# A change to a kernel

A Trainium2 kernel in Tile. Each change is traced through the code before it is run; then its result is given, and at the end why.

## The inputs

From the reference program:

~~~python
D_MODEL = 2048
BATCH = 1
SEQ = 256
DEPTH = 1
D_MIX = D_MODEL
CONV_W = D_MIX // 2
CONV_GROUPS = 16
GLA_HEADS = 4
GLA_DV = D_MIX - CONV_W
HEAD_V = GLA_DV // GLA_HEADS
GLA_DK = GLA_DV // 2
HEAD_K = GLA_DK // GLA_HEADS
GATE_RANK = 16
GATE_TAU = 16
CHUNK = 64
CONV_K = 3
D_FF = 5632
EPS = 1e-6
D_IN = 3 * CONV_W + 2 * GLA_DK + 2 * GLA_DV + GATE_RANK
kernel_name = "hybrid_conv_gla_convffn_adaln"
_drawn_inputs = setup_inputs
def setup_inputs(seed: int = 0) -> dict:
    key = jax.random.key(seed)
    ks = jax.random.split(key, 20)
    n = jax.random.normal
    f = jnp.float32
    L = DEPTH
    return {
        "x": n(ks[0], (BATCH, SEQ, D_MODEL), f),
        "c": n(ks[1], (BATCH, D_MODEL), f),
        "w_mod": n(ks[2], (L, D_MODEL, 6 * D_MODEL), f) * (0.5 * D_MODEL ** -0.5),
        "b_mod": 0.01 * n(ks[3], (L, 6 * D_MODEL), f),
        "mix_pre_w": 1.0 + 0.05 * n(ks[4], (L, D_MODEL), f),
        "mix_post_w": 1.0 + 0.05 * n(ks[5], (L, D_MODEL), f),
        "w_in": n(ks[6], (L, D_MODEL, D_IN), f) * D_MODEL ** -0.5,
        "conv_w": n(ks[7], (L, CONV_K, CONV_W), f) * CONV_K ** -0.5,
        "gate_w2": n(ks[8], (L, GATE_RANK, GLA_DK), f) * GATE_RANK ** -0.5,
        "gate_b": 0.01 * n(ks[9], (L, GLA_DK), f),
        "gla_norm_w": 1.0 + 0.05 * n(ks[10], (L, HEAD_V), f),
        "w_out": n(ks[11], (L, D_MIX, D_MODEL), f) * D_MIX ** -0.5,
        "ffn_pre_w": 1.0 + 0.05 * n(ks[12], (L, D_MODEL), f),
        "ffn_post_w": 1.0 + 0.05 * n(ks[13], (L, D_MODEL), f),
        "w_up": n(ks[14], (L, D_MODEL, 2 * D_FF), f) * D_MODEL ** -0.5,
        "ffn_conv_w": n(ks[15], (L, CONV_K, 2 * D_FF), f) * CONV_K ** -0.5,
        "w_down": n(ks[16], (L, D_FF, D_MODEL), f) * D_FF ** -0.5,
    }
def setup_inputs(seed=0):
    import zlib
    import numpy as np
    out = dict(_drawn_inputs(seed))
    spreads = {}
    factors = {'b_mod': 3.431,
     'mix_post_w': 3.486,
     'gate_b': 8.0,
     'gla_norm_w': 7.809,
     'ffn_pre_w': 2.985,
     'ffn_post_w': 3.92}
    for name, (base, spread) in spreads.items():
        noise = np.random.default_rng([zlib.crc32(name.encode()), seed]).standard_normal(out[name].shape)
        drawn = base * np.exp(spread * noise) if base else spread * noise
        out[name] = __import__('jax').numpy.asarray(drawn.astype(out[name].dtype))
    for name, factor in factors.items():
        out[name] = (out[name] * factor).astype(out[name].dtype)
    return out
~~~

## The kernel

This version passes the check below.

~~~python
from contextlib import ExitStack
import concourse.bass as bass
from concourse import mybir
from concourse._compat import with_exitstack
F32 = mybir.dt.float32
F32R = mybir.dt.float32r
BF16 = mybir.dt.bfloat16
U8 = mybir.dt.uint8
AF = mybir.ActivationFunctionType
ALU = mybir.AluOpType
AX = mybir.AxisListType
P = 128
D = 2048
T = 256
KT = D // P
DFF = 5632
EPS = 1e-6
NMIX = 48
HEADS = 4
TAU = 16.0
QS = 128.0 ** -0.5
CHUNKS = (2, 4, 5, 5)
NMASK = 6
NBIG = 26
GEND = -3
FULL = (6, 10, 14)
NRAW = 4
NHI = 3
NLO = 2
NHF = 3
class Unit:
    def __init__(self, prep, low, mm, fin=()):
        self.prep, self.low, self.mm, self.fin = prep, low, mm, fin
        self.early, self.pre, self.mid, self.late = [], [], [], []
def spread(steps, units):
    places = [p for u in units for p in (u.early, u.mid)]
    for i, f in enumerate(steps):
        places[i * len(places) // len(steps)].append(f)
def drive(units):
    due = {}
    n = len(units)
    units[0].prep()
    units[0].low()
    units[1].prep()
    for i, u in enumerate(units):
        for f in u.early:
            f()
        if i + 2 < n:
            units[i + 2].prep()
        if i + 1 < n:
            units[i + 1].low()
        for f in u.pre:
            f()
        u.mm()
        for f in u.mid:
            f()
        for f in due.pop(i, ()):
            f()
        for f in u.late:
            f()
        for lag, f in enumerate(u.fin):
            due.setdefault(i + 1 + lag, []).append(f)
    for i in sorted(due):
        for f in due[i]:
            f()
@with_exitstack
def layer_kernel(ctx: ExitStack, tc, x, c, w_mod, b_mod, mix_pre_w, mix_post_w, w_in, conv_w, gate_w2, gate_b,
                 gla_norm_w, w_out, ffn_pre_w, ffn_post_w, w_up, ffn_conv_w, w_down, ident_in, masks_in, out):
    nc = tc.nc
    x, out = x[0], out[0]
    w_mod, w_in, w_out, w_up, w_down = w_mod[0], w_in[0], w_out[0], w_up[0], w_down[0]
    const = ctx.enter_context(tc.tile_pool(name="const", bufs=1))
    small = ctx.enter_context(tc.tile_pool(name="small", bufs=1))
    big = ctx.enter_context(tc.tile_pool(name="big", bufs=NBIG))
    wts = ctx.enter_context(tc.tile_pool(name="wts", bufs=2))
    psp = ctx.enter_context(tc.tile_pool(name="psp", bufs=8, space=bass.MemoryType.PSUM))
    uid = [0]
    def nm(s):
        uid[0] += 1
        return f"{s}_{uid[0]}"
    def slot(shape, dt=F32):
        return big.tile(shape, dt, tag="big", name=nm("big"))
    def bank(shape):
        return psp.tile(shape, F32, tag="ps", name=nm("ps"))
    def col(n, name, dt=F32):
        return const.tile([P, n], dt, tag=name, name=name)
    def raw_tile(shape):
        return wts.tile(shape, F32, tag="raw", name=nm("raw"), bufs=NRAW)
    def stt(o, a, s, b, op0=ALU.mult, op1=ALU.add):
        nc.vector.scalar_tensor_tensor(o, a, s, b, op0=op0, op1=op1)
    def high(raw, shape):
        hi = wts.tile(shape, F32R, tag="wh", name=nm("wh"), bufs=NHI)
        nc.scalar.copy(hi, raw)
        return hi
    def low(raw, hi, shape):
        lo = wts.tile(shape, F32R, tag="wl", name=nm("wl"), bufs=NLO)
        nc.vector.tensor_sub(lo, raw, hi.bitcast(F32))
        return lo
    c_sb = col(KT, "c_sb")
    nc.scalar.dma_start(c_sb, c.rearrange("b (p j) -> p (b j)", j=KT))
    c_act = col(KT, "c_act")
    nc.scalar.activation(c_act, c_sb, AF.Silu)
    ident = col(P, "ident")
    nc.scalar.dma_start(ident, ident_in)
    ones = col(P, "ones")
    nc.gpsimd.memset(ones, 1.0)
    eps_t = col(1, "eps_t")
    nc.gpsimd.memset(eps_t, EPS)
    xs = [[slot([P, 1024]) for _ in range(2)] for _ in range(2)]
    NSV = 58
    sv_r = const.tile([NSV, P], F32, tag="sv_r", name="sv_r")
    sv = col(NSV, "sv")
    def small_columns():
        ps = bank([P, NSV])
        nc.tensor.transpose(ps, sv_r, ident[:NSV, :NSV])
        nc.vector.tensor_copy(sv, ps)
    pre_c, fpre_c = sv[:, 0:16], sv[:, 16:32]
    def conv_c(k, o):
        return sv[:, 32 + k * 8 + o:33 + k * 8 + o]
    fcw = const.tile([P, 3, 88], F32, tag="fcw", name="fcw")
    def load_fcw():
        fr = slot([88, 3, P])
        nc.gpsimd.dma_start(fr, ffn_conv_w.rearrange("l k (o p) -> (l o) k p", p=P))
        ps = bank([P, 3, 88])
        for k in range(3):
            nc.tensor.transpose(ps[:, k, :], fr[:, k, :], ident[:88, :88])
        nc.scalar.copy(fcw, ps)
    gla = {}
    alr_w = const.tile([P, KT, 16], F32, tag="alr_w", name="alr_w")
    def load_small():
        nc.gpsimd.dma_start(sv_r[0:16, :], mix_pre_w.rearrange("l (o p) -> (l o) p", p=P))
        nc.gpsimd.dma_start(sv_r[16:32, :], ffn_pre_w.rearrange("l (o p) -> (l o) p", p=P))
        nc.gpsimd.dma_start(sv_r[32:56, :], conv_w.rearrange("l k (o p) -> (l k o) p", p=P))
        nc.gpsimd.dma_start(sv_r[56:58, :], gla_norm_w.rearrange("l (o p) -> (l o) p", p=P))
        nc.gpsimd.dma_start(alr_w, w_in[:, 6144:6160].rearrange("(k p) n -> p k n", p=P))
    def load_gate():
        gw = gla["w"] = slot([17, 512])
        nc.gpsimd.dma_start(gw[0:16, :], gate_w2[0])
        nc.gpsimd.dma_start(gw[16:17, :], gate_b)
    def load_x(t):
        for h in range(2):
            nc.sync.dma_start(xs[t][h], x[t * P:(t + 1) * P, h * 1024:(h + 1) * 1024])
    masks = const.tile([P, NMASK, P], U8, tag="masks", name="masks")
    def load_masks():
        masks_f = slot([P, NMASK, P])
        nc.gpsimd.dma_start(masks_f, masks_in)
        nc.vector.tensor_copy(masks, masks_f)
    reset = col(T, "reset")
    nc.gpsimd.memset(reset, 1.0)
    for i in range(4):
        nc.gpsimd.memset(reset[:, i * 64:i * 64 + 1], 0.0)
    w_mod_v = w_mod.rearrange("(p j) (s n) -> p j s n", j=KT, s=6)
    b_mod_v = b_mod.rearrange("l (s n) -> l s n", s=6)
    def mod_steps(s0, n, a, w, nj):
        accs, steps, cur = [], [], {}
        def step(j):
            if j == 0:
                if n * w <= 1024:
                    acc = slot([P, n, w])
                else:
                    acc = wts.tile([P, n, w], F32, tag="macc", name=nm("macc"), bufs=2)
                nc.gpsimd.memset(acc, 0.0)
                nc.gpsimd.dma_start(acc[0:1, :, :], b_mod_v[:, s0:s0 + n, a:a + w])
                cur["acc"] = acc
                accs.extend(acc[:, s, :] for s in range(n))
            if j % nj == 0:
                cur["r"] = raw_tile([P, nj, n, w])
                if nj == 1:
                    nc.sync.dma_start(cur["r"][:, 0, :, :], w_mod_v[:, j, s0:s0 + n, a:a + w])
                else:
                    for s in range(n):
                        nc.sync.dma_start(cur["r"][:, :, s, :], w_mod_v[:, j:j + nj, s0 + s, a:a + w])
            stt(cur["acc"], cur["r"][:, j % nj, :, :], c_act[:, j:j + 1], cur["acc"])
        return accs, [lambda j=j: step(j) for j in range(KT)]
    def mod_columns(accs, n, pre, tagname):
        ash = const.tile([P, 2 * n], F32, tag=tagname, name=nm("ash"))
        pss = []
        def products():
            for s in range(2):
                for i in range(n):
                    if i % 4 == 0:
                        pss.append((s, i, min(4, n - i), bank([P, 4, P])))
                    nc.tensor.matmul(pss[-1][3][:, i % 4, :], accs[s][:, i * P:(i + 1) * P], ones,
                                     start=True, stop=True)
        def columns():
            for s, i, m, ps in pss:
                d = ash[:, s * n + i:s * n + i + m]
                if s == 0:
                    nc.vector.tensor_copy(d, ps[:, :m, 0])
                else:
                    stt(d, ps[:, :m, 0], 1.0, pre[:, i:i + m], ALU.add, ALU.mult)
        return ash, products, columns
    def mod_rows(accs, post):
        res = []
        for h in range(2):
            g = slot([P, 1024])
            nc.gpsimd.dma_start(g, post[:, h * 1024:(h + 1) * 1024].rearrange("a n -> (a n)").partition_broadcast(P))
            for q in range(2):
                ps = bank([P, 512])
                s = slice(q * 512, (q + 1) * 512)
                nc.tensor.matmul(ps, ones, accs[0][:, h * 1024 + q * 512:h * 1024 + (q + 1) * 512],
                                 start=True, stop=True)
                nc.vector.tensor_mul(g[:, s], ps, g[:, s])
            res.append(g)
        return res
    def rstd_of(ss, n, name):
        s1 = small.tile([P, 1], F32, tag=name + "s", name=nm(name))
        nc.vector.tensor_reduce(s1, ss[:, :n], AX.X, ALU.add)
        r = small.tile([P, 1], F32, tag=name + "r", name=nm(name))
        nc.scalar.activation(r, s1, AF.Sqrt, bias=eps_t, scale=1.0 / D)
        nc.vector.reciprocal(r, r)
        return r
    def warm_sqrt():
        w = small.tile([P, 1], F32, tag="warm", name=nm("warm"))
        nc.scalar.activation(w, eps_t, AF.Sqrt)
    def square_sum(src, dst):
        jk = wts.tile([P, 512], BF16, tag="junk", name=nm("junk"), bufs=1)
        nc.scalar.activation(jk[:, :src.shape[-1]], src, AF.Square, accum_out=dst)
    def norm_diag(t, name):
        ss = small.tile([P, 4], F32, tag=name + "ss", name=nm(name))
        for h in range(4):
            square_sum(xs[t][h // 2][:, (h % 2) * 512:(h % 2 + 1) * 512], ss[:, h:h + 1])
        r = rstd_of(ss, 4, name)
        dg = small.tile([P, P], F32, tag=f"diag{t}", name=nm(name))
        nc.vector.tensor_scalar_mul(dg, ident, r)
        return dg
    def turn_norm(diags, kts):
        ps = bank([P, 2, T])
        for i, k in enumerate(kts):
            for t in range(2):
                nc.tensor.matmul(ps[:, i, t * P:(t + 1) * P],
                                 xs[t][k // 8][:, (k % 8) * P:(k % 8 + 1) * P], diags[t], start=True, stop=True)
        return ps
    def modulate(ps, kts, ash, n, base, hf):
        for i, k in enumerate(kts):
            b = k - base
            nc.scalar.activation(hf[:, i, :], ps[:, i, :], AF.Identity,
                                 bias=ash[:, b:b + 1], scale=ash[:, n + b:n + b + 1])
    def act_high(kts, hf, hts):
        j, i0, m = kts[0] // 2, kts[0] % 2, len(kts)
        if j not in hts:
            hts[j] = slot([P, 2, 2, T], F32R)
        d, src = hts[j][:, i0:i0 + m, :, :], hf[:, :m, :]
        nc.scalar.copy(d[:, :, 0, :], src)
        return d, src
    def act_low(d, src):
        nc.vector.tensor_sub(d[:, :, 1, :], src, d[:, :, 0, :].bitcast(F32))
    def hf_tile():
        return wts.tile([P, 2, T], F32, tag="hf", name=nm("hf"), bufs=NHF)
    def act_split(dst, src):
        nc.scalar.copy(dst[:, :, 0, :], src)
        nc.vector.tensor_sub(dst[:, :, 1, :], src, dst[:, :, 0, :].bitcast(F32))
    def pairs(a, b):
        res = []
        while a < b:
            e = min(b, a - a % 2 + 2)
            res.append(tuple(range(a, e)))
            a = e
        return res
    bounds = [0]
    for n in CHUNKS:
        bounds.append(bounds[-1] + n)
    names = ("cb0", "cb1", "cc0", "cc1", "cx0", "cx1", "q", "k", "v0", "v1", "r0", "r1")
    proj = {}
    alr = const.tile([17, T], F32, tag="alr", name="alr")
    nc.gpsimd.memset(alr, 1.0)
    hts, h32 = {}, {}
    hf0 = slot([P, CHUNKS[0], T])
    def evac(ci, pair, ps):
        name = names[pair // 2]
        if name not in proj:
            proj[name] = slot([P, 4, T])
        dst = proj[name][:, (pair % 2) * 2:(pair % 2) * 2 + 2, :]
        if ci == 0:
            nc.scalar.activation(dst, ps, AF.Copy, scale=QS if name == "q" else 1.0)
        elif name == "q":
            stt(dst, ps, QS, dst)
        else:
            nc.vector.tensor_add(dst, dst, ps)
    def modulate_chunk(ci, ash):
        k0, k1 = bounds[ci], bounds[ci + 1]
        kept = []
        def first():
            for kts in pairs(k0, k1):
                ps = turn_norm(dg1, kts)
                hf = hf0 if ci == 0 else hf_tile()
                modulate(ps, kts, ash, CHUNKS[ci], k0, hf)
                for i, k in enumerate(kts):
                    h32.setdefault(ci, {})[k] = hf[:, i, :]
                kept.append((kts, hf, act_high(kts, hf, hts) if ci else None))
        def second():
            ps = bank([P, T])
            for kts, hf, parts in kept:
                for i, k in enumerate(kts):
                    nc.tensor.matmul(ps[:16, :], alr_w[:, k, :], hf[:, i, :], start=(k == k0), stop=(k == k1 - 1))
                if parts:
                    act_low(*parts)
            if ci == 0:
                nc.vector.tensor_copy(alr[:16, :], ps[:16, :])
            else:
                nc.vector.tensor_add(alr[:16, :], alr[:16, :], ps[:16, :])
        return first, second
    def in_units(ci):
        k0, n = bounds[ci], CHUNKS[ci]
        if n <= 4:
            groups = [tuple(range(g, g + 4)) for g in list(range(24, 48, 4)) + list(range(0, 24, 4))]
        else:
            groups = [tuple(range(g, g + 3)) for g in (24, 27, 30, 33)] + [(36, 37), (38, 39)]
            for o, m in ((0, 3), (3, 3), (6, 2)):
                groups += [tuple(range(g + o, g + o + m)) for g in (8, 16, 0)]
            groups += [(40, 41, 42), (43, 44, 45), (46, 47)]
        banks = {}
        def unit(tiles, plain):
            m = len(tiles)
            cur = {}
            def prep():
                r = raw_tile([P, n, m * P])
                nc.sync.dma_start(r, w_in[k0 * P:(k0 + n) * P, tiles[0] * P:(tiles[-1] + 1) * P]
                                  .rearrange("(k p) n -> p k n", p=P))
                cur["w"] = (r,) if plain else (high(r, [P, n, m * P]),)
                cur["r"] = r
            def lows():
                if not plain:
                    cur["w"] += (low(cur["r"], cur["w"][0], [P, n, m * P]),)
            def mm():
                w = cur["w"]
                for o, nt in enumerate(tiles):
                    if nt // 2 not in banks:
                        banks[nt // 2] = bank([P, 2, T])
                    ps = banks[nt // 2][:, nt % 2, :]
                    cs = slice(o * P, (o + 1) * P)
                    for kk in range(n):
                        k = k0 + kk
                        st, sp = kk == 0, kk == n - 1
                        if plain:
                            nc.tensor.matmul(ps, w[0][:, kk, cs], h32[ci][k], start=st, stop=sp)
                        else:
                            ht = hts[k // 2]
                            nc.tensor.matmul(ps, w[0][:, kk, cs], ht[:, k % 2, 0, :], start=st, stop=False)
                            nc.tensor.matmul(ps, w[0][:, kk, cs], ht[:, k % 2, 1, :], start=False, stop=False)
                            nc.tensor.matmul(ps, w[1][:, kk, cs], ht[:, k % 2, 0, :], start=False, stop=sp)
            def fin():
                for nt in tiles:
                    if nt % 2 == 1:
                        evac(ci, nt // 2, banks[nt // 2])
            return Unit(prep, lows, mm, [fin])
        return [unit(g, ci == 0 or (ci == len(CHUNKS) - 1 and i in FULL)) for i, g in enumerate(groups)]
    mts = {}
    def conv_pair(i):
        s = slice((i % 2) * 2, (i % 2) * 2 + 2)
        def first():
            cb, cc, cx = (proj[n + str(i // 2)][:, s, :] for n in ("cb", "cc", "cx"))
            nc.vector.tensor_mul(cc, cc, cx)
            for j in range(2):
                nc.scalar.activation(cx[:, j, :], cc[:, j, :], AF.Copy, scale=conv_c(2, 2 * i + j))
            for tap, d in ((1, 1), (0, 2)):
                for j in range(2):
                    stt(cx[:, j, d:], cc[:, j, :T - d], conv_c(tap, 2 * i + j), cx[:, j, d:])
            nc.vector.tensor_mul(cb, cb, cx)
            mts[i] = slot([P, 2, 2, T], F32R)
            nc.scalar.copy(mts[i][:, :, 0, :], cb)
        def second():
            cb = proj["cb" + str(i // 2)][:, s, :]
            nc.vector.tensor_sub(mts[i][:, :, 1, :], cb, mts[i][:, :, 0, :].bitcast(F32))
        return first, second
    flat = lambda a: a.rearrange("p h t -> p (h t)")
    halves = lambda a, w: flat(a).rearrange("p (n a w) -> p n a w", a=2, w=w)
    def gla_gate0():
        b = gla["b"] = slot([P, HEADS, T])
        gla["qk"] = [(slot([P, HEADS, T]), slot([P, HEADS, T])) for _ in range(2)]
        qb, kb = gla["qk"][0]
        pss = []
        for hh in range(2):
            ps = bank([P, 2, T])
            for i in range(2):
                h = hh * 2 + i
                nc.tensor.matmul(ps[:, i, :], gla["w"][:, h * P:(h + 1) * P], alr, start=True, stop=True)
            pss.append(ps)
        gla["z"] = pss
    def gla_gate1():
        qb, kb = gla["qk"][0]
        for hh, ps in enumerate(gla["z"]):
            nc.scalar.activation(qb[:, hh * 2:hh * 2 + 2, :], ps, AF.Abs)
        nc.scalar.activation(kb, qb, AF.Exp, scale=-1.0)
        nc.scalar.activation(qb, kb, AF.Ln, bias=ones[:, 0:1])
    def gla_gate2():
        b, (qb, kb) = gla["b"], gla["qk"][0]
        for hh, ps in enumerate(gla["z"]):
            hs = slice(hh * 2, hh * 2 + 2)
            stt(kb[:, hs, :], ps, 0.0, qb[:, hs, :], ALU.min, ALU.subtract)
        for h in range(HEADS):
            nc.vector.tensor_tensor_scan(b[:, h, :], reset, kb[:, h, :], 0.0, ALU.mult, ALU.add)
        q2, k2 = gla["qk"][1]
        nc.gpsimd.memset(q2, 0.0)
        nc.gpsimd.memset(k2, 0.0)
    def gla_v(t):
        v = gla.setdefault("v", {})
        v[t] = slot([P, 1024])
        for g in range(2):
            ps = bank([P, 4, P])
            for i in range(4):
                nc.tensor.transpose(ps[:, i, :], proj[f"v{g}"][:, i, t * P:(t + 1) * P], ident)
            nc.scalar.copy(v[t][:, g * 512:(g + 1) * 512], ps)
    def gla_s():
        sa = slot([P, 2, HEADS, P])
        gla["s"] = [sa[:, 0, :, :], slot([P, HEADS, P]), sa[:, 1, :, :]]
        nc.gpsimd.memset(sa, 0.0)
    def gla_scores(kb, qb, jt, it):
        ps = bank([P, HEADS, P])
        for h in range(HEADS):
            nc.tensor.matmul(ps[:, h, :], kb[:, h, jt * P:(jt + 1) * P], qb[:, h, it * P:(it + 1) * P],
                             start=True, stop=True)
        return ps
    def mask_of(i):
        return masks[:, i:i + 1, :].to_broadcast([P, HEADS, P])
    def gla_level(lv):
        w = 1 << max(lv, 0)
        pss = []
        def tensors():
            return (gla["b"], *gla["qk"][lv % 2], proj["q"], proj["k"])
        def diff():
            b, qb, kb, q, k = tensors()
            if lv == 0:
                return
            if lv < 6:
                v3 = lambda a: flat(a).rearrange("p (n m) -> p n m", m=2 * w)
                r = halves(b, w)[:, :, 0, w - 1:w].to_broadcast([P, 512 // w, 2 * w])
                nc.vector.tensor_sub(v3(qb), v3(b), r)
            elif lv == 6:
                bl, kl = halves(b, w), halves(kb, w)
                r = bl[:, :, 0, w - 1:w].to_broadcast([P, 8, w])
                nc.vector.tensor_sub(kl[:, :, 0, :], bl[:, :, 0, :], r)
            else:
                r0, r1, r2 = (b[:, :, i:i + 1].to_broadcast([P, HEADS, 64]) for i in (63, 127, 191))
                nc.vector.tensor_sub(kb[:, :, 64:128], b[:, :, 64:128], r1)
                nc.vector.tensor_sub(kb[:, :, 0:64], b[:, :, 0:64], r0)
                nc.vector.tensor_sub(kb[:, :, 0:64], kb[:, :, 0:64], r1)
                nc.vector.tensor_add(qb[:, :, 192:256], b[:, :, 192:256], r2)
        def decay():
            b, qb, kb, q, k = tensors()
            if lv == 0:
                r = halves(b, 1)
                nc.vector.tensor_sub(halves(qb, 1)[:, :, 1, :], r[:, :, 1, :], r[:, :, 0, :])
                nc.scalar.activation(halves(qb, 1)[:, :, 1, :], halves(qb, 1)[:, :, 1, :], AF.Exp, scale=1.0 / TAU)
            elif lv < 6:
                nc.scalar.activation(halves(kb, w)[:, :, 0, :], halves(qb, w)[:, :, 0, :], AF.Exp, scale=-1.0 / TAU)
                nc.scalar.activation(halves(qb, w)[:, :, 1, :], halves(qb, w)[:, :, 1, :], AF.Exp, scale=1.0 / TAU)
            elif lv == 6:
                kl = halves(kb, w)[:, :, 0, :]
                nc.scalar.activation(kl, kl, AF.Exp, scale=-1.0 / TAU)
                nc.scalar.activation(halves(qb, w)[:, :, 1, :], halves(b, w)[:, :, 1, :], AF.Exp, scale=1.0 / TAU)
            else:
                nc.scalar.activation(kb[:, :, 0:128], kb[:, :, 0:128], AF.Exp, scale=-1.0 / TAU)
                nc.scalar.activation(qb[:, :, 128:192], b[:, :, 128:192], AF.Exp, scale=1.0 / TAU)
                nc.scalar.activation(qb[:, :, 192:256], qb[:, :, 192:256], AF.Exp, scale=1.0 / TAU)
        def mult():
            b, qb, kb, q, k = tensors()
            for o, a, i in ((kb, k, 0), (qb, q, 1)):
                if lv == 0 and i == 0:
                    continue
                d = halves(o, w)[:, :, i, :]
                nc.vector.tensor_mul(d, d, halves(a, w)[:, :, i, :])
        def products():
            b, qb, kb, q, k = tensors()
            if lv == -1:
                pss.extend(gla_scores(k, q, t, t) for t in range(2))
            elif lv == 7:
                pss.append(gla_scores(kb, qb, 0, 1))
            else:
                pss.extend(gla_scores(k if lv == 0 else kb, qb, t, t) for t in range(2))
        def put():
            s = gla["s"]
            if lv == 7:
                nc.scalar.copy(s[1], pss[0])
                return
            for t, ps in enumerate(pss):
                if lv >= 4:
                    for j0 in range(0, P, 2 * w):
                        nc.scalar.copy(s[2 * t][j0:j0 + w, :, j0 + w:j0 + 2 * w], ps[j0:j0 + w, :, j0 + w:j0 + 2 * w])
                else:
                    nc.vector.copy_predicated(s[2 * t], mask_of(lv + 1), ps)
        return diff, decay, mult, products, put
    def gla_out():
        st = {}
        def outputs():
            v, s = gla["v"], gla["s"]
            st["ss"] = small.tile([P, 2 * HEADS], F32, tag="gss", name="gss")
            st["ps"] = []
            for t in range(2):
                for g in range(2):
                    ps = bank([P, 2, 256])
                    for i in range(2):
                        h = g * 2 + i
                        hs = slice(h * 256, (h + 1) * 256)
                        if t == 0:
                            nc.tensor.matmul(ps[:, i, :], s[0][:, h, :], v[0][:, hs], start=True, stop=True)
                        else:
                            nc.tensor.matmul(ps[:, i, :], s[1][:, h, :], v[0][:, hs], start=True, stop=False)
                            nc.tensor.matmul(ps[:, i, :], s[2][:, h, :], v[1][:, hs], start=False, stop=True)
                    st["ps"].append(ps)
        def norms():
            ss = st["ss"]
            for t in range(2):
                for h in range(HEADS):
                    square_sum(st["ps"][2 * t + h // 2][:, h % 2, :], ss[:, t * 4 + h:t * 4 + h + 1])
            rs = small.tile([P, 2 * HEADS], F32, tag="grs", name="grs")
            nc.scalar.activation(rs, ss, AF.Sqrt, bias=eps_t, scale=1.0 / 256)
            nc.vector.reciprocal(rs, rs)
            st["rs"] = rs
        def scaled():
            rs = st["rs"]
            st["o"] = []
            for t in range(2):
                o = slot([P, 4, 256])
                for h in range(HEADS):
                    nc.scalar.activation(o[:, h, :], st["ps"][2 * t + h // 2][:, h % 2, :], AF.Copy,
                                         scale=rs[:, t * 4 + h:t * 4 + h + 1])
                st["o"].append(o)
        def turn(e2):
            st[e2] = ps = bank([P, 2, T])
            for i in range(2):
                for t in range(2):
                    nc.tensor.transpose(ps[:, i, t * P:(t + 1) * P], st["o"][t][:, e2, i * P:(i + 1) * P], ident)
        def gate(e2):
            r = proj[f"r{e2 // 2}"][:, (e2 % 2) * 2:(e2 % 2) * 2 + 2, :]
            for i in range(2):
                stt(r[:, i, :], st[e2][:, i, :], sv[:, 56 + i:57 + i], r[:, i, :], ALU.mult, ALU.mult)
            mts[4 + e2] = slot([P, 2, 2, T], F32R)
            act_split(mts[4 + e2], r)
        return outputs, norms, scaled, turn, gate
    def gate_silu(g):
        nc.scalar.activation(proj[f"r{g}"], proj[f"r{g}"], AF.Silu)
    ssy = [small.tile([P, 4], F32, tag=f"ssy{t}", name=f"ssy{t}") for t in range(2)]
    zs = [[None, None], [None, None]]
    gpw = []
    def z_part(t, n, ps):
        if zs[t][n // 2] is None:
            zs[t][n // 2] = slot([P, 1024])
        cs = slice((n % 2) * 512, (n % 2 + 1) * 512)
        square_sum(ps, ssy[t][:, n:n + 1])
        nc.vector.tensor_mul(zs[t][n // 2][:, cs], ps, gpw[n // 2][:, cs])
    def dense(ps, a, i, t, w, kk, ns, st, sp):
        ts_ = slice(t * P, (t + 1) * P)
        nc.tensor.matmul(ps, a[:, i, 0, ts_], w[0][:, kk, ns], start=st, stop=False)
        nc.tensor.matmul(ps, a[:, i, 0, ts_], w[1][:, kk, ns], start=False, stop=False)
        nc.tensor.matmul(ps, a[:, i, 1, ts_], w[0][:, kk, ns], start=False, stop=sp)
    def out_units(nh):
        pss, ws = {}, {}
        def block(k, t):
            for n in range(2):
                dense(pss[t, n], mts[k // 2], k % 2, t, ws[k // 2], k % 2, slice(n * 512, (n + 1) * 512),
                      k == 0, k == 15)
        def unit(k2):
            cur = {}
            def prep():
                r = raw_tile([P, 2, 1024])
                nc.sync.dma_start(r, w_out[k2 * 256:(k2 + 1) * 256, nh * 1024:(nh + 1) * 1024]
                                  .rearrange("(k p) n -> p k n", p=P))
                cur["w"] = (high(r, [P, 2, 1024]),)
                cur["r"] = r
            def lows():
                cur["w"] += (low(cur["r"], cur["w"][0], [P, 2, 1024]),)
            def mm():
                if not pss:
                    pss.update({(t, n): bank([P, 512]) for t in range(2) for n in range(2)})
                ws[k2] = cur["w"]
                todo = [(2 * k2, 0), (2 * k2, 1), (2 * k2 + 1, 0), (2 * k2 + 1, 1)]
                if k2 == 6:
                    todo = [(12, 0), (13, 0)]
                elif k2 == 7:
                    todo = [(14, 0), (15, 0), (12, 1), (13, 1), (14, 1), (15, 1)]
                for k, t in todo:
                    block(k, t)
            def fin():
                for t in range(2):
                    for n in range(2):
                        z_part(t, nh * 2 + n, pss[t, n])
            return Unit(prep, lows, mm, [fin] if k2 == 7 else [])
        return [unit(k2) for k2 in range(8)]
    h2 = {}
    gs = [None] * 11
    part = {}
    def ffn_stages(og, mode, pss):
        gi, val = og % 11, og >= 11
        ch = og * 4 if not val else 44 + gi * 4
        st = {}
        def taps(o0):
            for tap, d in ((1, 1), (0, 2)):
                for o in range(o0, o0 + 2):
                    stt(st["c"][:, o, d:], st["u"][o][:, :T - d], fcw[:, tap, ch + o:ch + o + 1], st["c"][:, o, d:])
        def first():
            if mode == "part":
                part[og] = slot([P, 4, T])
                for o in range(4):
                    nc.scalar.copy(part[og][:, o, :], pss[o])
                return
            st["u"] = pss
            if mode == "rest":
                st["u"] = [part[og][:, o, :] for o in range(4)]
                for u, ps in zip(st["u"], pss):
                    nc.vector.tensor_add(u, u, ps)
            st["c"] = slot([P, 4, T])
            if not val:
                gs[gi] = st["c"]
            for o in range(4):
                nc.scalar.activation(st["c"][:, o, :], st["u"][o], AF.Copy, scale=fcw[:, 2, ch + o:ch + o + 1])
            if mode == "all":
                taps(0)
        def second():
            if mode == "rest":
                taps(0)
            taps(2)
        def third():
            if val:
                nc.vector.tensor_mul(gs[gi], gs[gi], st["c"])
            else:
                nc.scalar.activation(st["c"], st["c"], AF.Silu)
        def both():
            first()
            second()
        return [first] if mode == "part" else [both, third] if og == 21 else [first, second, third]
    def up_units(og, ks, mode):
        c0 = og * 512 if og < 11 else DFF + (og - 11) * 512
        pss = []
        def unit(k0):
            cur = {}
            def prep():
                r = raw_tile([P, 4, 512])
                nc.sync.dma_start(r, w_up[k0 * P:(k0 + 4) * P, c0:c0 + 512].rearrange("(k p) n -> p k n", p=P))
                cur["w"] = (high(r, [P, 4, 512]),)
                cur["r"] = r
            def lows():
                cur["w"] += (low(cur["r"], cur["w"][0], [P, 4, 512]),)
            def mm():
                wh, wl = cur["w"]
                if k0 == ks[0]:
                    pss.extend(bank([P, T]) for _ in range(4))
                for kk in range(4):
                    k = k0 + kk
                    ht = h2[k // 2]
                    st, sp = (k == ks[0]), (k == ks[-1])
                    for o in range(4):
                        cs = slice(o * P, (o + 1) * P)
                        nc.tensor.matmul(pss[o], wh[:, kk, cs], ht[:, k % 2, 0, :], start=st, stop=False)
                        nc.tensor.matmul(pss[o], wh[:, kk, cs], ht[:, k % 2, 1, :], start=False, stop=False)
                        nc.tensor.matmul(pss[o], wl[:, kk, cs], ht[:, k % 2, 0, :], start=False, stop=sp)
            return Unit(prep, lows, mm, ffn_stages(og, mode, pss) if k0 + 4 > ks[-1] else [])
        return [unit(k0) for k0 in range(ks[0], ks[-1], 4)]
    NK = DFF // P
    LASTK = 4
    down = {"ps": {}}
    gts = {}
    def finish_row(t):
        r = rstd_of(ssy[t], 4, f"rz{t}")
        for h in range(2):
            stt(xs[t][h], zs[t][h], r, xs[t][h])
            nc.sync.dma_start(out[t * P:(t + 1) * P, h * 1024:(h + 1) * 1024], xs[t][h])
    def down_unit(k):
        cur = {}
        def prep():
            r = raw_tile([P, 2048])
            nc.sync.dma_start(r, w_down[k * P:(k + 1) * P, :])
            r3 = r.rearrange("p (k n) -> p k n", k=1)
            cur["r"] = r3
            if k < NK - LASTK:
                cur["w"] = (high(r3, [P, 1, 2048]),)
            else:
                down[k] = ([], [])
                for h in range(2):
                    hi = slot([P, 1, 1024], F32R)
                    nc.scalar.copy(hi, r3[:, :, h * 1024:(h + 1) * 1024])
                    down[k][0].append(hi)
            if k % 2 == 0:
                gts[k // 2] = slot([P, 2, 2, T], F32R)
                nc.scalar.copy(gts[k // 2][:, :, 0, :], gs[k // 4][:, k % 4:k % 4 + 2, :])
        def lows():
            if k < NK - LASTK:
                cur["w"] += (low(cur["r"], cur["w"][0], [P, 1, 2048]),)
            else:
                for h in range(2):
                    lo = slot([P, 1, 1024], F32R)
                    nc.vector.tensor_sub(lo, cur["r"][:, :, h * 1024:(h + 1) * 1024], down[k][0][h].bitcast(F32))
                    down[k][1].append(lo)
            if k % 2 == 0:
                g = gts[k // 2]
                nc.vector.tensor_sub(g[:, :, 1, :], gs[k // 4][:, k % 4:k % 4 + 2, :], g[:, :, 0, :].bitcast(F32))
        def mm():
            if k < NK - LASTK:
                down[k] = cur["w"]
                todo = {0: [(0, 0)], 1: [(1, 0), (0, 1), (1, 1)]}.get(k, [(k, 0), (k, 1)])
                for kk, t in todo:
                    for n in range(4):
                        if kk == 0:
                            down["ps"][t, n] = bank([P, 512])
                        dense(down["ps"][t, n], gts[kk // 2], kk % 2, t, down[kk], 0,
                              slice(n * 512, (n + 1) * 512), kk == 0, False)
            elif k == NK - 1:
                for t in range(2):
                    for n in range(4):
                        for kl in range(NK - LASTK, NK):
                            his, los = down[kl]
                            dense(down["ps"][t, n], gts[kl // 2], kl % 2, t, (his[n // 2], los[n // 2]), 0,
                                  slice((n % 2) * 512, (n % 2 + 1) * 512), False, kl == NK - 1)
        def fin():
            for t in range(2):
                zs[t][0] = zs[t][1] = None
            for t in range(2):
                for n in range(4):
                    z_part(t, n, down["ps"][t, n])
                finish_row(t)
        return Unit(prep, lows, mm, [fin] if k == NK - 1 else [])
    accs, steps = mod_steps(0, 2, bounds[0] * P, CHUNKS[0] * P, 4)
    dg1 = []
    for j, f in enumerate(steps):
        f()
        if j in (0, 4):
            load_x(j // 4)
        if j == 0:
            load_small()
        if j in (7, 11):
            dg1.append(norm_diag(j // 4 - 1, f"n1{j // 4 - 1}"))
    small_columns()
    ash, products, columns = mod_columns(accs, CHUNKS[0], pre_c[:, :CHUNKS[0]], "ash0")
    products()
    columns()
    for f in modulate_chunk(0, ash):
        f()
    chunks = [in_units(ci) for ci in range(len(CHUNKS))]
    outs = [out_units(nh) for nh in range(2)]
    owait = outs[0] + outs[1]
    allin = [u for c in chunks for u in c] + owait
    ends = []
    for c in chunks:
        ends.append((ends[-1] if ends else 0) + len(c))
    at = 0
    for ci in range(1, len(CHUNKS)):
        n, us = CHUNKS[ci], chunks[ci - 1]
        st = {}
        st["accs"], steps = mod_steps(0, 2, bounds[ci] * P, n * P, 2 if n <= 4 else 1)
        spread(steps, allin[at:ends[ci - 1] - 3])
        at = ends[ci - 1] - 3
        def cols(ci=ci, n=n, st=st):
            st["ash"], products, st["columns"] = mod_columns(st["accs"], n, pre_c[:, bounds[ci]:bounds[ci + 1]], f"ash{ci}")
            products()
        def mod0(ci=ci, st=st):
            st["columns"]()
            st["m"] = modulate_chunk(ci, st["ash"])
            st["m"][0]()
        us[-2].early.append(cols)
        us[-2].late.append(mod0)
        us[-1].mid.append(lambda st=st: st["m"][1]())
    tail = chunks[-1] + owait
    gacc, gsteps = mod_steps(2, 1, 0, 2048, 1)
    spread(gsteps, allin[at:ends[-1] + GEND])
    owait[max(GEND + 1, 4)].late.append(lambda: gpw.extend(mod_rows(gacc, mix_post_w)))
    f1, fsteps = mod_steps(3, 2, 0, 1024, 1)
    spread(fsteps, allin[ends[-1] + GEND:-3])
    st_f = {}
    def f_columns(i, accs):
        st_f[i], products, columns = mod_columns(accs, 8, fpre_c[:, i * 8:i * 8 + 8], f"ashf{i}")
        products()
        columns()
    chunks[1][0].late.append(load_gate)
    chunks[1][0].late.append(load_masks)
    tail[0].late.append(gla_gate0)
    tail[1].early.append(gla_gate1)
    tail[1].late.append(gla_gate2)
    levels = [-1, 0, 1, 2, 3, 4, 5, 6, 7]
    tail[3].late.append(gla_s)
    tail[7].late.append(lambda: gla_v(0))
    tail[8].late.append(lambda: gla_v(1))
    G0 = 3
    for i, lv in enumerate(levels):
        diff, decay, mult, products, put = gla_level(lv)
        if lv >= 0:
            tail[G0 + i].late.append(diff)
            tail[G0 + i + 1].early.append(decay)
            tail[G0 + i + 1].late.append(mult)
        tail[G0 + i + 2].early.append(products)
        tail[G0 + i + 2].late.append(put)
    outputs, norms, scaled, turn, gate = gla_out()
    GO = G0 + len(levels) + 3
    tail[GO].early.append(outputs)
    tail[GO].late.append(norms)
    tail[GO + 1].early.append(scaled)
    tail[17].late.append(lambda: gate_silu(0))
    tail[18].late.append(lambda: gate_silu(1))
    for e in range(4):
        tail[18 + e // 2].late.append(lambda e=e: gate(e))
    for e in range(4):
        tail[17 + e // 2].late.append(lambda e=e: turn(e))
    for i, u in enumerate((9, 12, 13, 15)):
        c1, c2 = conv_pair(i)
        tail[u].late.append(c1)
        tail[u + 1].late.append(c2)
    owait[8].late.append(warm_sqrt)
    owait[9].late.append(load_fcw)
    A = [0, 11, 1, 12, 2, 13, 3, 14, 4, 15]
    s1 = [u for og in A for u in up_units(og, range(8), "part")]
    rest = [[u for og in (g, g + 11) for u in up_units(og, range(8, 16), "rest")] for g in range(5)]
    full = [[u for og in (g, g + 11) for u in up_units(og, range(16), "all")] for g in range(5, 11)]
    s2 = []
    for i in range(6):
        s2 += (rest[i] if i < 5 else []) + full[i]
    def second_norm():
        owait[-1].fin[0]()
        owait[-1].fin = []
        f_columns(0, f1)
        dg2 = []
        for t in range(2):
            ry = rstd_of(ssy[t], 4, f"ry{t}")
            for q in range(4):
                s = slice((q % 2) * 512, (q % 2 + 1) * 512)
                stt(xs[t][q // 2][:, s], zs[t][q // 2][:, s], ry, xs[t][q // 2][:, s])
            dg2.append(norm_diag(t, f"n2{t}"))
        st_f["dg"] = dg2
        norm_part(0, dg2)
    def norm_part(i, dg2):
        for k in range(i * 8, i * 8 + 8, 2):
            hf = hf_tile()
            modulate(turn_norm(dg2, (k, k + 1)), (k, k + 1), st_f[i], 8, i * 8, hf)
            act_low(*act_high((k, k + 1), hf, h2))
    s1[0].pre.append(second_norm)
    f2, fsteps2 = mod_steps(3, 2, 1024, 1024, 1)
    spread(fsteps2, s1[:-2])
    def rest_norm():
        f_columns(1, f2)
        norm_part(1, st_f["dg"])
    s1[-1].pre.append(rest_norm)
    gacc2, gsteps2 = mod_steps(5, 1, 0, 2048, 1)
    spread(gsteps2, s2[4:60])
    def rows2():
        gpw[:] = mod_rows(gacc2, ffn_post_w)
    s2[61].late.append(rows2)
    downs = [down_unit(k) for k in range(NK)]
    downs[4].late.append(warm_sqrt)
    drive([u for c in chunks for u in c] + owait + s1 + s2 + downs)
_INS = ['x', 'c', 'w_mod', 'b_mod', 'mix_pre_w', 'mix_post_w', 'w_in', 'conv_w', 'gate_w2', 'gate_b', 'gla_norm_w',
        'w_out', 'ffn_pre_w', 'ffn_post_w', 'w_up', 'ffn_conv_w', 'w_down']
_OUTS = [((1, 256, 2048), 'float32')]
def _constants():
    import numpy as np
    j = np.arange(P)[:, None]
    i = np.arange(P)[None, :]
    masks = np.zeros((P, NMASK, P), np.float32)
    masks[:, 0] = i == j
    for lv in range(NMASK - 1):
        w = 1 << lv
        m = (i // (2 * w) == j // (2 * w)) & (i // w % 2 == 1) & (j // w % 2 == 0)
        masks[:, lv + 1] = m
    return {"ident": np.eye(P, dtype=np.float32), "masks": masks}
def build(nc, tc_args=None, arrays=None):
    import concourse.tile as _tile
    args = []
    for name, a in arrays.items():
        args.append(nc.dram_tensor(f"in_{name}_dram", a.shape, mybir.dt.from_np(a.dtype), kind="ExternalInput").ap())
    for i, (shape, dtype) in enumerate(_OUTS):
        args.append(nc.dram_tensor(f"out_{i}_dram", shape, getattr(mybir.dt, dtype), kind="ExternalOutput").ap())
    with _tile.TileContext(nc, **(tc_args or {})) as tc:
        with tc.manual_schedule():
            layer_kernel(tc, *args)
def kernel(**inputs):
    import numpy as np
    import concourse.bacc as bacc
    from concourse.bass_utils import run_bass_kernel_spmd
    arrays = {name: np.ascontiguousarray(inputs[name]) for name in _INS}
    arrays.update(_constants())
    nc = bacc.Bacc("TRN2", target_bir_lowering=False, num_devices=1)
    build(nc, None, arrays)
    r = run_bass_kernel_spmd(nc, [{f"in_{n}_dram": a for n, a in arrays.items()}], core_ids=[0])
    return r.results[0]["out_0_dram"]
~~~

## The check

Each version is built for the chip and then run in the instruction-level simulator with its race detector on. The run must end, and the outputs must be finite and agree with the reference within bounds. A version can fail by a data race, a semaphore race, a deadlock, NaN or inf, wrong values, a read of memory that it has not written, or a refusal by the build. The simulator fills memory that was never written with NaN and refuses most reads of bytes that still belong to an earlier tile. Tile gives a tile its slot at its first write; tiles of one tag take their slots in the order in which the code first writes them, while other ready work may be reordered; a deadlock over slots is found when the kernel is built.

## Change 1, to the kernel above

~~~diff
--- before.py
+++ after.py
@@ -21,10 +21,12 @@
 QS = 128.0 ** -0.5
 CHUNKS = (2, 4, 5, 5)
 NMASK = 6
-NBIG = 26
-GEND = -3
+XRE = 10
+NA = 10
+NBIG = 23
+MODS = (9, 20, 35, 54, 73)
 FULL = (6, 10, 14)
-NRAW = 4
+NRAW = 5
 NHI = 3
 NLO = 2
 NHF = 3
@@ -106,7 +108,7 @@
     nc.gpsimd.memset(ones, 1.0)
     eps_t = col(1, "eps_t")
     nc.gpsimd.memset(eps_t, EPS)
-    xs = [[slot([P, 1024]) for _ in range(2)] for _ in range(2)]
+    xs = [[None, None], [None, None]]
     NSV = 58
     sv_r = const.tile([NSV, P], F32, tag="sv_r", name="sv_r")
     sv = col(NSV, "sv")
@@ -139,6 +141,7 @@
         nc.gpsimd.dma_start(gw[16:17, :], gate_b)
     def load_x(t):
         for h in range(2):
+            xs[t][h] = slot([P, 1024])
             nc.sync.dma_start(xs[t][h], x[t * P:(t + 1) * P, h * 1024:(h + 1) * 1024])
     masks = const.tile([P, NMASK, P], U8, tag="masks", name="masks")
     def load_masks():
@@ -190,10 +193,8 @@
                 else:
                     stt(d, ps[:, :m, 0], 1.0, pre[:, i:i + m], ALU.add, ALU.mult)
         return ash, products, columns
-    def mod_rows(accs, post):
-        res = []
-        for h in range(2):
-            g = slot([P, 1024])
+    def mod_rows(accs, post, parts):
+        for h, g in enumerate(parts):
             nc.gpsimd.dma_start(g, post[:, h * 1024:(h + 1) * 1024].rearrange("a n -> (a n)").partition_broadcast(P))
             for q in range(2):
                 ps = bank([P, 512])
@@ -201,8 +202,7 @@
                 nc.tensor.matmul(ps, ones, accs[0][:, h * 1024 + q * 512:h * 1024 + (q + 1) * 512],
                                  start=True, stop=True)
                 nc.vector.tensor_mul(g[:, s], ps, g[:, s])
-            res.append(g)
-        return res
+        return parts
     def rstd_of(ss, n, name):
         s1 = small.tile([P, 1], F32, tag=name + "s", name=nm(name))
         nc.vector.tensor_reduce(s1, ss[:, :n], AX.X, ALU.add)
@@ -647,7 +647,7 @@
             return Unit(prep, lows, mm, ffn_stages(og, mode, pss) if k0 + 4 > ks[-1] else [])
         return [unit(k0) for k0 in range(ks[0], ks[-1], 4)]
     NK = DFF // P
-    LASTK = 4
+    LASTK = 3
     down = {"ps": {}}
     gts = {}
     def finish_row(t):
@@ -737,8 +737,8 @@
         n, us = CHUNKS[ci], chunks[ci - 1]
         st = {}
         st["accs"], steps = mod_steps(0, 2, bounds[ci] * P, n * P, 2 if n <= 4 else 1)
-        spread(steps, allin[at:ends[ci - 1] - 3])
-        at = ends[ci - 1] - 3
+        spread(steps, allin[at:MODS[ci - 1]])
+        at = MODS[ci - 1]
         def cols(ci=ci, n=n, st=st):
             st["ash"], products, st["columns"] = mod_columns(st["accs"], n, pre_c[:, bounds[ci]:bounds[ci + 1]], f"ash{ci}")
             products()
@@ -751,10 +751,10 @@
         us[-1].mid.append(lambda st=st: st["m"][1]())
     tail = chunks[-1] + owait
     gacc, gsteps = mod_steps(2, 1, 0, 2048, 1)
-    spread(gsteps, allin[at:ends[-1] + GEND])
-    owait[max(GEND + 1, 4)].late.append(lambda: gpw.extend(mod_rows(gacc, mix_post_w)))
+    spread(gsteps, allin[at:MODS[3]])
+    owait[max(MODS[3] + 1 - ends[-1], 4)].late.append(lambda: gpw.extend(mod_rows(gacc, mix_post_w, [slot([P, 1024]) for _ in range(2)])))
     f1, fsteps = mod_steps(3, 2, 0, 1024, 1)
-    spread(fsteps, allin[ends[-1] + GEND:-3])
+    spread(fsteps, allin[MODS[3]:MODS[4]])
     st_f = {}
     def f_columns(i, accs):
         st_f[i], products, columns = mod_columns(accs, 8, fpre_c[:, i * 8:i * 8 + 8], f"ashf{i}")
@@ -794,14 +794,15 @@
         tail[u].late.append(c1)
         tail[u + 1].late.append(c2)
     owait[8].late.append(warm_sqrt)
+    for t in range(2):
+        owait[XRE + t].late.append(lambda t=t: load_x(t))
     owait[9].late.append(load_fcw)
-    A = [0, 11, 1, 12, 2, 13, 3, 14, 4, 15]
+    A = [0, 11, 1, 12, 2, 13, 3, 14, 4, 15][:NA]
     s1 = [u for og in A for u in up_units(og, range(8), "part")]
-    rest = [[u for og in (g, g + 11) for u in up_units(og, range(8, 16), "rest")] for g in range(5)]
-    full = [[u for og in (g, g + 11) for u in up_units(og, range(16), "all")] for g in range(5, 11)]
     s2 = []
-    for i in range(6):
-        s2 += (rest[i] if i < 5 else []) + full[i]
+    for g in (0, 5, 1, 6, 2, 7, 3, 8, 4, 9, 10):
+        for og in (g, g + 11):
+            s2 += up_units(og, range(8, 16), "rest") if og in A else up_units(og, range(16), "all")
     def second_norm():
         owait[-1].fin[0]()
         owait[-1].fin = []
@@ -822,18 +823,19 @@
             act_low(*act_high((k, k + 1), hf, h2))
     s1[0].pre.append(second_norm)
     f2, fsteps2 = mod_steps(3, 2, 1024, 1024, 1)
-    spread(fsteps2, s1[:-2])
+    spread(fsteps2, allin[MODS[4]:] + s1[:-2])
     def rest_norm():
         f_columns(1, f2)
         norm_part(1, st_f["dg"])
     s1[-1].pre.append(rest_norm)
     gacc2, gsteps2 = mod_steps(5, 1, 0, 2048, 1)
-    spread(gsteps2, s2[4:60])
+    spread(gsteps2, s2[4:58])
     def rows2():
-        gpw[:] = mod_rows(gacc2, ffn_post_w)
-    s2[61].late.append(rows2)
+        g = wts.tile([P, 2048], F32, tag="macc", name="gpw2", bufs=2)
+        gpw[:] = mod_rows(gacc2, ffn_post_w, [g[:, 0:1024], g[:, 1024:2048]])
     downs = [down_unit(k) for k in range(NK)]
     downs[4].late.append(warm_sqrt)
+    s2[59].late.append(rows2)
     drive([u for c in chunks for u in c] + owait + s1 + s2 + downs)
 _INS = ['x', 'c', 'w_mod', 'b_mod', 'mix_pre_w', 'mix_post_w', 'w_in', 'conv_w', 'gate_w2', 'gate_b', 'gla_norm_w',
         'w_out', 'ffn_pre_w', 'ffn_post_w', 'w_up', 'ffn_conv_w', 'w_down']
~~~

### Trace

1. Hunks in diff order.
   - Constants: `NBIG` 26→23 (tag "big"), `NRAW` 4→5 (tag "raw"), new `XRE`, `NA`, `MODS`; `GEND` removed.
   - `xs` starts as None, and `load_x` now creates the four "big" tiles.
   - `mod_rows` writes into passed `parts`.
   - `LASTK` 4→3 (down weights in "big").
   - The step ranges for chunks 1 to 3, `gacc` and `f1` follow `MODS` (tags "macc", "raw", and "big" for chunk 1's accumulator).
   - `load_x` runs again at `owait[10]` and `owait[11]`.
   - `A` is sliced by `NA`, and `s2` is built by a new loop.
   - `f2` starts at `allin[73]`.
   - `gacc2` uses `s2[4:58]`, and `rows2` moves to `s2[59]` with a "macc" tile.

2. Space. Every "big" tile is at most 4 KiB, so that tag loses 12 KiB. A "raw" slot is 8 KiB (`[P, 2048]`), so that tag gains 8 KiB. The "macc" maximum stays 8 KiB, because `[P, 2048]` F32 equals `gacc`. The total shrinks by 4 KiB.

3. Unit numbers. Chunk lengths are 12, 12, 18, 18, so `ends` is 12, 24, 42, 60. `owait` is `allin[60..75]`, and `tail[j]` is `allin[42+j]`. `s1` has 20 units and `s2` has 68. The new loop gives pairs 0, 5, 1, 6, 2, 7, 3, 8, 4, 9, 10, the old order, with `A` whole.

4. Are modulation accumulators complete before use? Chunk 1: steps in 0..8, read at unit 10. Chunk 2: 9..19, read at 22. Chunk 3: 20..34, read at 40. `gacc`: 35..53, read at `owait[max(54+1-60, 4)]` = `owait[4]`, unit 64. `f1`: 54..72, read in `second_norm` at `s1[0].pre`. `f2`: `allin[73:]` plus `s1[:-2]`, read at `s1[-1].pre`. `gacc2`: up to `s2[57]`, read at `s2[59].late`. All are complete.

5. The two "macc" slots, in order of first write:
   - chunk 2 (unit 9) and chunk 3 (unit 20) take the pair;
   - `gacc` at 35 needs chunk 2's, last read at 22;
   - `f1` at 54 needs chunk 3's, read at 40;
   - `f2` at 73 needs `gacc`'s, read at 64;
   - `gacc2` at `s2[4]` needs `f1`'s, read at `s1[0].pre`;
   - `gpw2` at `s2[59]` needs `f2`'s, read at `s1[-1].pre`, while `gacc2` sits in the other slot.

   No tile waits on something issued after its own readers, so no cycle exists here.

6. Does the second `load_x` replace data still needed? Of the first tiles, `xs[t][1]` is last read by `turn_norm` for k=11..15 in chunk 3's `first()`, at unit 40.late, and `xs[t][0]` for k=6 and 7 in chunk 2's `first()`, at unit 22.late. Nothing writes `xs` before `second_norm`, so reloading x restores the same values. The next reader is the `stt(xs[t][q // 2]...)` in `second_norm`, traced after units 70 and 71; it reads the new tiles, and Tile orders it behind their DMAs. `norm_diag(0)` at j=7 follows `load_x(0)` at j=0, and `norm_diag(1)` at j=11 follows j=4, so no None is indexed.

7. "big" occupancy up to the out projection, limit 23.
   - Unit 12: xs 4, proj 12, `hts` 1 and 2, `gw`, `masks_f` = 20.
   - Unit 22.late: xs 2 (`xs[t][0]` is last read for k=6 and 7), proj 12, `hts` 1..5, `gw` = 20.
   - Unit 40.late: xs 2, proj 12, `hts` 3..7, `gw` = at most 20. Afterwards xs, `hts` 3 and 4 and, after `gla_gate0`, `gw` die.
   - tail[1]: proj 12, `hts` 5..7, b and four qk = 20. `gla_s` writes `sa`: 21 (`s[1]` is not written until level 7).
   - tail[7] `gla_v(0)`: 22. tail[8] `gla_v(1)`: 23, exactly full; then v0 and v1 of proj die, giving 21.
   - tail[9] `mts[0]`: 22. At tail[12].early level 6's products and level 7's decay finish `qk[0]` and `b`, giving 19. Later additions land below that.

   Fits, with no slack at tail[8].

8. Recheck of one figure in step 7: after `mts[0]` (22), three deaths (`b` and the two `qk[0]` tiles) give 19 as stated; an earlier tail[12] write does not exist, so that count stands.

9. Out projection. `mts` 8, `gpw` 2, `zs` 2 (unit 68), `fr`, reloaded xs 4 = at most 17. `second_norm` adds two `zs`, and then `h2` 0..3 after `mts` is spent. Well clear.

10. Up projection, the tightest phase. After `rest_norm` and the tenth `part`: xs 4, `h2` 8, `part` 10 = 22.
    - Pair 0: `c` of og 0 is written at `s2[2]`: 23. `part[0]` dies in `second` at `s2[3]`. og 11's `c` at `s2[4]`: 23 again. After its `third` at `s2[6]`: 21.
    - Pair 5: `gs[5]` 22, og 16's `c` 23 at `s2[12]`. Its `third` is due at `s2[14]`, where og 1's `first` also writes a tile. `due` lists the stages in append order, so the product precedes that write: 22, then 23.
    - The pattern repeats: a rest pair loses one net, a full pair gains one. After pair 4: 4+8+9 = 21. Pair 9 ends at 22.
    - og 10: `gs[10]` at `s2[64]` makes 4+8+11 = 23.

    Could the next tile be the 24th? It is `gts[0]`, in the prep of downs[0] at `s2[66]`. og 21's unit at `s2[64]` was the last reader of `h2` 0 and 1, `s2[65]` of 2 and 3, so slots return through matmuls issued earlier. og 21's `c` comes after its last unit, when all `h2` is spent. No cycle. Had `rows2` kept two "big" tiles the sum would be over; it uses "macc" now.

11. Down projection. It opens with gs 11, xs 4, `gts` 2 and one `c`: 18. At the end: `his`+`los` 3×2×2 = 12, `gts[20]` and `gts[21]`, xs 4 = 18, plus `gs[10]` until copied; the four `zs` reach 22 or 23. `zs` writes depend on the final matmuls, and those need no `zs`.

12. `LASTK` = 3: k=40 now goes through `high`/`low` and its `mm` in order. k=41..43 are collected and multiplied at k=43 by `range(41, 44)`, stop at 43. `gts[20]` is made at the even k=40 and serves 41. `lows(43)` runs at unit 42, so every list is filled. Each k is accumulated once.

13. `rows2` and PSUM. At `s2[59].late`, og 20 holds four banks until `second` at `s2[61]`, and `mod_rows` takes the other four. og 10's matmuls at `s2[60]` wait for `tensor_mul`, which vector has ahead of any later work; it needs only the broadcast DMA and `gacc2`. Operands are one PSUM input and one SBUF input: legal, since the Trainium skill's PSUM page allows VectorE one PSUM tensor. Old `gpw` is last read in `second_norm`; the new halves cover columns 0..1023 and 1024..2047, both DMA-filled first, and are read only in `fin`.

14. "raw" with five slots: the plain chunk 0 holds at most units i, i+1, i+2 and one modulation tile, four in all. Sync issues in order, and each release sits on already issued work.

15. Weighing. No fault survived. The riskiest change is `NBIG` = 23, full at tail[8], through `s2` and at `gs[10]`; it is closed by the `due` order in `drive` and by the `h2` releases at `s2[64]`. The reload of x is closed by `xs[t][h] = slot([P, 1024])` before its DMA. The forecast is that the version passes; the residual risk is a slot deadlock from a miscounted tile.

Verdict before the run: it passes the check (chance of passing: 89 in 100).

### Result

The version passed the check.

## Why change 1 passed

A near version deadlocked:

~~~text
DeadlockException: Deadlock detected!
Tile raw_1127_10020 (needed by I-10021, InstDMACopy from kernel.py::666) is waiting for a slot of tag 'raw' of pool 'wts' (bufs=4); all of that tag's slots are held by raw_1107_9878, raw_1117_9926, raw_1120_9957, raw_1124_9989.
Tile ps_1112_9912 (needed by I-9913, InstMatmult from kernel.py::205) is waiting for a slot of tag 'ps' of pool 'psp' (bufs=8); all of that tag's slots are held by ps_1073_9610, ps_1074_9614, ps_1075_9618, ps_1076_9622, ps_1081_9658, ps_1082_9662, ps_1083_9666, ps_1084_9670.
[cut]
~~~

From that version to this one:

~~~diff
--- before.py
+++ after.py
@@ -23,10 +23,9 @@
 NMASK = 6
 XRE = 10
-GPW2 = 8
 NA = 10
-NBIG = 26
-MODS = (9, 21, 39, 57, 73)
+NBIG = 23
+MODS = (9, 20, 35, 54, 73)
 FULL = (6, 10, 14)
-NRAW = 4
+NRAW = 5
 NHI = 3
 NLO = 2
@@ -195,8 +194,6 @@
                     stt(d, ps[:, :m, 0], 1.0, pre[:, i:i + m], ALU.add, ALU.mult)
         return ash, products, columns
-    def mod_rows(accs, post):
-        res = []
-        for h in range(2):
-            g = slot([P, 1024])
+    def mod_rows(accs, post, parts):
+        for h, g in enumerate(parts):
             nc.gpsimd.dma_start(g, post[:, h * 1024:(h + 1) * 1024].rearrange("a n -> (a n)").partition_broadcast(P))
             for q in range(2):
@@ -206,6 +203,5 @@
                                  start=True, stop=True)
                 nc.vector.tensor_mul(g[:, s], ps, g[:, s])
-            res.append(g)
-        return res
+        return parts
     def rstd_of(ss, n, name):
         s1 = small.tile([P, 1], F32, tag=name + "s", name=nm(name))
@@ -757,5 +753,5 @@
     gacc, gsteps = mod_steps(2, 1, 0, 2048, 1)
     spread(gsteps, allin[at:MODS[3]])
-    owait[max(MODS[3] + 1 - ends[-1], 4)].late.append(lambda: gpw.extend(mod_rows(gacc, mix_post_w)))
+    owait[max(MODS[3] + 1 - ends[-1], 4)].late.append(lambda: gpw.extend(mod_rows(gacc, mix_post_w, [slot([P, 1024]) for _ in range(2)])))
     f1, fsteps = mod_steps(3, 2, 0, 1024, 1)
     spread(fsteps, allin[MODS[3]:MODS[4]])
@@ -836,8 +832,9 @@
     spread(gsteps2, s2[4:58])
     def rows2():
-        gpw[:] = mod_rows(gacc2, ffn_post_w)
+        g = wts.tile([P, 2048], F32, tag="macc", name="gpw2", bufs=2)
+        gpw[:] = mod_rows(gacc2, ffn_post_w, [g[:, 0:1024], g[:, 1024:2048]])
     downs = [down_unit(k) for k in range(NK)]
     downs[4].late.append(warm_sqrt)
-    downs[GPW2].late.append(rows2)
+    s2[59].late.append(rows2)
     drive([u for c in chunks for u in c] + owait + s1 + s2 + downs)
 _INS = ['x', 'c', 'w_mod', 'b_mod', 'mix_pre_w', 'mix_post_w', 'w_in', 'conv_w', 'gate_w2', 'gate_b', 'gla_norm_w',
~~~

The easiest place to break was the PSUM bank supply for `rows2`. `mod_rows` asks for four banks (two halves, two `q` each), and tag "ps" has eight.

At `s2[59].late` og 20 holds four: two until its `first` at `s2[60]`, which runs `taps(0)`, and two until its `second` at `s2[61]`. Og 9 gave its four back by `s2[57]`. Four are therefore free, and each is released by `nc.vector.tensor_mul(g[:, s], ps, g[:, s])` before og 10 needs its own at `s2[60]`. The kernel before the change used `s2[61].late`, after og 20's `second`, and was safe in the same way.

The near version wrote `downs[GPW2].late.append(rows2)` with `GPW2 = 8`. From downs[0] and downs[1] onward, `down["ps"][t, n] = bank([P, 512])` holds all eight until `fin` after downs[43]. The message fits: `ps_1112_9912`, needed by I-9913 in `mod_rows`, waits on eight holders numbered in two groups of four, likely those two units. Their release needs later down matmuls and `gpw` itself, which `rows2` writes. The waiting `raw` tile is likely a consequence of the stalled matmuls. The deciding rule, eight banks held to the end, comes from the code and the message.

The trace in hindsight. Step 13 decided it: og 20's four banks plus the four of `mod_rows` make eight, with release by `tensor_mul`. Step 15 ranked `NBIG` = 23 as the riskiest item instead, while the near version failed on banks.

One detail of step 13 is false: og 20 does not hold all four banks until `second`, because in mode "all" `taps(0)` runs in `first`, so two banks are last read at `s2[60]`. All four are still held when og 10's matmuls at `s2[60]` are issued, so the count of eight stands. Recounts agree: 12, 24, 42, 60 unit ends; 20 and 68 up units; 23 "big" tiles at tail[8] and at `s2[64]`.

The pass settles the doubt about a miscounted "big" tile and the order of first writes in "macc". It settles nothing about the chip.

To carry over. When a late helper that needs PSUM banks is moved between phases, count the banks held at its new place until their last reader, and check that none of those readers depends on the helper's own output.
